# A change to a kernel

A Trainium2 kernel in Tile. Each change is traced through the code before it is run; then its result is given, and at the end why.

## The inputs

From the reference program:

~~~python
D_MODEL = 1024
BATCH = 1
SEQ = 512
DEPTH = 2
HEAD_DIM = 64
HEADS_PER_GROUP = 8
DILATION_GROUPS = ((128, 1), (512, 4), (2048, 16))
N_GROUPS = len(DILATION_GROUPS)
N_ATTN_HEADS = N_GROUPS * HEADS_PER_GROUP
QKV_WIDTH = N_ATTN_HEADS * HEAD_DIM
ATTN_OUT = HEADS_PER_GROUP * HEAD_DIM
CONV_WIDTH = D_MODEL
CONV_K = 3
D_FF = ((8 * D_MODEL // 3) + 127) // 128 * 128
IN_WIDTH = 3 * QKV_WIDTH + 3 * CONV_WIDTH + 2 * D_MODEL
NUM_BUCKETS = 32
MAX_DISTANCE = 2048
BLOCK = 128
N_SUB = 3
EPS = 1e-6
NEG_INF = -1e30
kernel_name = "hybrid_macaron_conv_dilated_attn"
_drawn_inputs = setup_inputs
def setup_inputs(seed: int = 0) -> dict:
    key = jax.random.key(seed)
    ks = jax.random.split(key, 16)
    f32 = jnp.float32
    def nrm(k, shape, fan_in):
        return jax.random.normal(k, shape, f32) * (fan_in ** -0.5)
    return {
        "x": jax.random.normal(ks[0], (BATCH, SEQ, D_MODEL), f32),
        "c": jax.random.normal(ks[1], (BATCH, D_MODEL), f32),
        "ada_w": nrm(ks[2], (DEPTH, D_MODEL, N_SUB * 3 * D_MODEL), D_MODEL),
        "ada_b": 0.02 * jax.random.normal(ks[3], (DEPTH, N_SUB * 3 * D_MODEL), f32),
        "norm_g": 1.0 + 0.05 * jax.random.normal(ks[4], (DEPTH, N_SUB, D_MODEL), f32),
        "ffn_w_gate": nrm(ks[5], (DEPTH, 2, D_MODEL, D_FF), D_MODEL),
        "ffn_w_up": nrm(ks[6], (DEPTH, 2, D_MODEL, D_FF), D_MODEL),
        "ffn_w_down": nrm(ks[7], (DEPTH, 2, D_FF, D_MODEL), D_FF),
        "w_in": nrm(ks[8], (DEPTH, D_MODEL, IN_WIDTH), D_MODEL),
        "conv_w": nrm(ks[9], (DEPTH, CONV_K, CONV_WIDTH), CONV_K),
        "w_conv_out": nrm(ks[10], (DEPTH, CONV_WIDTH, D_MODEL), CONV_WIDTH),
        "w_attn_out": nrm(ks[11], (DEPTH, ATTN_OUT, D_MODEL), ATTN_OUT),
        "w_o": nrm(ks[12], (DEPTH, D_MODEL, D_MODEL), D_MODEL),
        "rel_bias": 0.5 * jax.random.normal(ks[13], (NUM_BUCKETS, N_ATTN_HEADS), f32),
        "final_g": 1.0 + 0.05 * jax.random.normal(ks[14], (D_MODEL,), f32),
    }
def setup_inputs(seed=0):
    import zlib
    import numpy as np
    out = dict(_drawn_inputs(seed))
    spreads = {}
    factors = {}
    for name, (base, spread) in spreads.items():
        noise = np.random.default_rng([zlib.crc32(name.encode()), seed]).standard_normal(out[name].shape)
        drawn = base * np.exp(spread * noise) if base else spread * noise
        out[name] = __import__('jax').numpy.asarray(drawn.astype(out[name].dtype))
    for name, factor in factors.items():
        out[name] = (out[name] * factor).astype(out[name].dtype)
    return out
~~~

## The kernel

This version passes the check below.

~~~python
from contextlib import ExitStack
import numpy as np
import concourse.bass as bass
import concourse.tile as tile
from concourse import mybir
from concourse._compat import with_exitstack
from concourse.masks import make_identity
F32 = mybir.dt.float32
F32R = mybir.dt.float32r
AF = mybir.ActivationFunctionType
ALU = mybir.AluOpType
AX = mybir.AxisListType
P = 128
D = 1024
S = 512
NC = D // P
DEPTH = 2
DFF = 2816
QKV = 1536
EPS = 1e-6
NEG = -1e30
BUCKETS = 32
MAX_DISTANCE = 2048
DILATIONS = (1, 4, 16)
C_Q, C_K, C_V, C_B, C_C, C_H, C_GC, C_GA = 0, 1536, 3072, 4608, 5632, 6656, 7680, 8704
FF_PARTS = ((0, 6), (6, 12), (12, 16), (16, 19), (19, 22))
LAST = 3
YLEN = 384
N_R, N_F, RAWS = 36, 25, 4
AHEAD = 4
CONV_STEPS = (4, 8)
RATE_FIRST, RATE_FFN, RATE_MIX = 0.8, 0.4, 0.2
def bucket_rows():
    exact = BUCKETS // 2
    out = np.zeros((BUCKETS + 1, 3, YLEN), np.float32)
    for g, dil in enumerate(DILATIONS):
        for y in range(YLEN):
            delta = 255 - y
            if g == 0:
                ok, dist = 0 <= delta <= 128, delta
            elif g == 1:
                ok, dist = 0 <= delta <= 127, delta * 4
            else:
                ok, dist = 0 <= delta <= 127 and delta % 4 == 0, delta * 4
            if not ok:
                out[BUCKETS, g, y] = NEG
                continue
            d = np.maximum(np.array([dist]), 1).astype(np.float32)
            large = exact + (np.log(d / exact) / np.log(MAX_DISTANCE / exact) * (BUCKETS - exact)).astype(np.int32)
            large = np.minimum(large, BUCKETS - 1)
            out[int(np.where(dist < exact, dist, large)[0]), g, y] = 1.0
    return out.reshape(BUCKETS + 1, 3 * YLEN)
class Slots:
    def __init__(self, buf, n):
        self.buf, self.free = buf, list(range(n))
    def take(self, n=1):
        for i in self.free:
            if all(i + j in self.free for j in range(n)):
                for j in range(n):
                    self.free.remove(i + j)
                return Slot(self, i, n)
        raise ValueError("no slot is free")
class Slot:
    def __init__(self, home, i, n):
        self.home, self.i, self.n = home, i, n
        self.ap = home.buf[:, i] if n == 1 else home.buf[:, i:i + n].rearrange("p a b -> p (a b)")
    def give(self):
        self.home.free += range(self.i, self.i + self.n)
@with_exitstack
def trunk(ctx: ExitStack, tc: tile.TileContext, x, c, ada_w, ada_b, norm_g, ffn_w_gate, ffn_w_up, ffn_w_down,
          w_in, conv_w, w_conv_out, w_attn_out, w_o, rel_bias, final_g, buckets, out):
    nc = tc.nc
    V, A, T, G = nc.vector, nc.scalar, nc.tensor, nc.gpsimd
    const = ctx.enter_context(tc.tile_pool(name="const", bufs=1))
    wp = ctx.enter_context(tc.tile_pool(name="wp", bufs=3))
    sp = ctx.enter_context(tc.tile_pool(name="sp", bufs=2))
    ps = ctx.enter_context(tc.tile_pool(name="ps", bufs=1, space=bass.MemoryType.PSUM))
    dr = ctx.enter_context(tc.tile_pool(name="dr", bufs=1, space=bass.MemoryType.DRAM))
    R = Slots(const.tile([P, N_R, S], F32R, name="slots_r"), N_R)
    F = Slots(const.tile([P, N_F, S], F32, name="slots_f"), N_F)
    BANKS = {"mm": 4, "at": 2, "o": 2}
    def bank(tag):
        return ps.tile([P, S], F32, tag=tag, bufs=BANKS[tag], name=tag)
    turn = [0]
    def any_bank():
        turn[0] += 1
        return bank(("mm", "mm", "at", "mm", "mm", "o", "at", "o")[turn[0] % 8])
    def f(ap):
        return ap.bitcast(F32)
    def sub(out_, a, b):
        V.tensor_tensor(out_, a, b, op=ALU.subtract)
    attending = []
    modulating = {"gen": None, "rate": 0.0, "due": 0.0}
    now = [0]
    def tick():
        now[0] += 1
        if modulating["gen"] is not None:
            modulating["due"] += modulating["rate"]
            while modulating["due"] >= 1.0:
                modulating["due"] -= 1.0
                next(modulating["gen"], None)
        for s in list(attending):
            if s["at"] > now[0]:
                continue
            wait = next(s["gen"], None)
            if wait is None:
                attending.remove(s)
            elif wait:
                s["at"] = now[0] + wait
                return
    def finish_attending():
        while attending:
            tick()
    def modulate(*gens):
        def one_by_one():
            for rate, g in gens:
                modulating["rate"] = rate
                yield from g
        modulating.update(gen=one_by_one(), rate=1.0, due=0.0)
    def finish_modulating():
        for _ in modulating["gen"]:
            pass
    def load(*srcs):
        raw = wp.tile([P, 8, 2 * P], F32, tag="raw", bufs=RAWS, name="raw")
        col = 0
        for s in srcs:
            kc, n = s.shape[0] // P, s.shape[1]
            nc.sync.dma_start(raw[:, :kc, col:col + n], s.rearrange("(k p) m -> p k m", p=P))
            col += n
        return raw
    class Unit:
        def __init__(self, raw, kc, col):
            self.raw, self.kc, self.col = raw, kc, col
            self.parts = {}
        def split(self, part=None, eng=None):
            for i in range(-(-self.kc // 4)) if part is None else (part,):
                if i in self.parts:
                    continue
                n = min(4, self.kc - 4 * i)
                hi, lo = R.take(), R.take()
                src = self.raw[:, 4 * i:4 * i + n, self.col:self.col + P]
                hv, lv = (s.ap[:, :n * P].rearrange("p (k m) -> p k m", m=P) for s in (hi, lo))
                A.copy(hv, src)
                (eng or V).tensor_tensor(lv, src, f(hv), op=ALU.subtract)
                self.parts[i] = hi, lo
        def __call__(self, k):
            hi, lo = self.parts[k // 4]
            c_ = slice(k % 4 * P, k % 4 * P + P)
            return hi.ap[:, c_], lo.ap[:, c_]
        def give(self):
            for pair in self.parts.values():
                for s in pair:
                    s.give()
    def halves_of(raw, kc):
        return [Unit(raw, kc, 0), Unit(raw, kc, P)]
    count = [0]
    def step(dst, w, xs, cols, first, last, ticks=True):
        (hi, lo), (xh, xl) = w, xs
        T.matmul(dst, hi, xh[:, cols], start=first, stop=False)
        T.matmul(dst, hi, xl[:, cols], start=False, stop=False)
        T.matmul(dst, lo, xh[:, cols], start=False, stop=last)
        count[0] += 1
        if ticks and count[0] % 2 == 0:
            tick()
    ALL = slice(0, S)
    HALF = (slice(0, S // 2), slice(S // 2, S))
    def project(jobs, rhs, kc):
        for _, u in jobs:
            u.split()
        for k in range(kc):
            for dst, u in jobs:
                step(dst, u(k), rhs(k), ALL, k == 0, k == kc - 1)
        for _, u in jobs:
            u.give()
    ident = const.tile([P, P], F32, name="ident")
    make_identity(nc, ident)
    ones = const.tile([P, 1], F32, name="ones")
    G.memset(ones, 1.0)
    minus_half = const.tile([P, 4], F32, name="minus_half")
    G.memset(minus_half, -0.5)
    xT = const.tile([P, NC, S], F32, name="xT")
    hh = const.tile([P, NC, S], F32R, name="hh")
    hl = const.tile([P, NC, S], F32R, name="hl")
    def h(k):
        return hh[:, k], hl[:, k]
    vec = const.tile([P, 2 * 72 + 112], F32, name="vec")
    V_C, V_N, V_CW, V_F = 144, 152, 200, 248
    def rows(srcs, col):
        n = sum(s.shape[0] for s in srcs)
        st = sp.tile([P, P], F32, tag="rows", bufs=2, name="rows")
        at = 0
        for s in srcs:
            nc.scalar.dma_start(st[at:at + s.shape[0]], s)
            at += s.shape[0]
        def end():
            pt = bank("at")
            T.transpose(pt[:, :n], st[:n], ident[:n, :n])
            V.tensor_copy(vec[:, col:col + n], pt[:, :n])
        return end
    mods, ready = {}, set()
    def mod(l, s, j):
        if (l, s, j) not in mods:
            mods[l, s, j] = const.tile([P, NC], F32, name=f"mod{l}{s}{j}")
        return mods[l, s, j]
    def modulation_end(l, s, j, dst, src, k):
        n = dst.shape[1]
        b = l * 72 + s * 24 + j * 8 + k
        V.tensor_tensor(dst, src, vec[:, b:b + n], op=ALU.add)
        if j == 1:
            g = V_N + l * 24 + s * 8 + k
            V.scalar_tensor_tensor(dst, dst, 1.0, vec[:, g:g + n], op0=ALU.add, op1=ALU.mult)
        elif j == 2 and s != 1:
            V.tensor_scalar(dst, dst, 0.5, None, op0=ALU.mult)
    def weighted(acc, w, k):
        if k == 0:
            V.tensor_scalar(acc, w, cs[:, 0:1], None, op0=ALU.mult)
        else:
            V.scalar_tensor_tensor(acc, w, cs[:, k:k + 1], acc, op0=ALU.mult, op1=ALU.add)
    def partition_sums(acc):
        flat = F.take()
        V.transpose(flat.ap, acc)
        part = sp.tile([P, 16], F32, tag="part", bufs=2, name="part")
        V.tensor_reduce(part, flat.ap.rearrange("p (j i) -> p j i", i=32), op=ALU.add, axis=AX.X)
        flat.give()
        four = sp.tile([32, 4, 16], F32, tag="four", bufs=2, name="four")
        for a in range(4):
            G.tensor_copy(four[:, a], part[32 * a:32 * a + 32])
        one = sp.tile([32, 16], F32, tag="one", bufs=2, name="one")
        V.tensor_reduce(one, four.rearrange("p a j -> p j a"), op=ALU.add, axis=AX.X)
        dot = sp.tile([P, 4], F32, tag="dot", bufs=2, name="dot")
        for a in range(4):
            G.tensor_copy(dot[32 * a:32 * a + 32], one.rearrange("p (k a) -> p a k", a=4)[:, a])
        return dot
    def modulation(l, s, j):
        m = mod(l, s, j)
        ahead = []
        def fetch(n):
            if n < 2 * NC:
                w = F.take()
                col = s * 3 * D + j * D + n // NC * S
                nc.sync.dma_start(w.ap, ada_w[l, n % NC * P:(n % NC + 1) * P, col:col + S])
                ahead.append(w)
        for n in range(AHEAD):
            fetch(n)
        for half in range(2):
            acc_slot = F.take()
            acc = acc_slot.ap
            for k in range(NC):
                w = ahead.pop(0)
                weighted(acc, w.ap, k)
                w.give()
                fetch(half * NC + k + AHEAD)
                yield
            yield
            dot = partition_sums(acc)
            acc_slot.give()
            yield
            modulation_end(l, s, j, m[:, 4 * half:4 * half + 4], dot, 4 * half)
            if half:
                ready.add((l, s, j))
            yield
    def rstd_of(st, n, eng=V):
        w = sp.tile([P, 4, 4], F32, tag="rs", bufs=3, name="rs")
        ms, q, e = (w[:, k, :n] for k in range(3))
        eng.tensor_scalar(ms, st, 1.0 / D, EPS, op0=ALU.mult, op1=ALU.add)
        G.tensor_tensor(q, ms, minus_half[:, :n], op=ALU.pow)
        G.tensor_tensor(e, q, q, op=ALU.mult)
        G.tensor_tensor(e, e, ms, op=ALU.mult)
        G.tensor_scalar(e, e, -0.5, 1.5, op0=ALU.mult, op1=ALU.add)
        G.tensor_tensor(q, q, e, op=ALU.mult)
        return q
    def broadcast(q, n):
        rb = bank("at")
        for r in range(n):
            T.transpose(rb[:, r * P:(r + 1) * P], q[:, r:r + 1].to_broadcast([P, P]), ident)
        return rb
    def modulated(l, s, k, rb, cols):
        a, b = mods[l, s, 1][:, k:k + 1], mods[l, s, 0][:, k:k + 1]
        n = cols.stop - cols.start
        t, u = F.take(), F.take()
        V.tensor_tensor(t.ap[:, :n], xT[:, k, cols], rb[:, :n], op=ALU.mult)
        A.activation(hh[:, k, cols], t.ap[:, :n], AF.Identity, bias=b, scale=a)
        if k % 2:
            G.tensor_scalar(u.ap[:, :n], t.ap[:, :n], a, b, op0=ALU.mult, op1=ALU.add)
        else:
            A.activation(u.ap[:, :n], t.ap[:, :n], AF.Identity, bias=b, scale=a)
        sub(hl[:, k, cols], u.ap[:, :n], f(hh[:, k, cols]))
        t.give()
        u.give()
    def residual(m, acc, gate, cols=ALL):
        V.scalar_tensor_tensor(xT[:, m, cols], acc, gate[:, m:m + 1], xT[:, m, cols], op0=ALU.mult, op1=ALU.add)
    class Norm:
        def __init__(self, half):
            self.cols, self.sq = HALF[half], []
        def add(self, m):
            s = F.take()
            sq = s.ap[:, :S // 2]
            A.activation(sq, xT[:, m, self.cols], AF.Square)
            if 0 < m < NC - 2:
                acc = self.sq[0].ap[:, :S // 2]
                G.tensor_tensor(acc, acc, sq, op=ALU.add)
                s.give()
            else:
                self.sq.append(s)
        def rstd(self):
            st = bank("at")
            for r in range(2):
                for n, s in enumerate(self.sq):
                    T.matmul(st[:, r:r + 1], s.ap[:, r * P:(r + 1) * P], ones, start=n == 0, stop=n == len(self.sq) - 1)
            for s in self.sq:
                s.give()
            return rstd_of(st[:, :2], 2)
    class Last:
        def __init__(self, src):
            rows_ = src.rearrange("(k p) m -> p k m", p=P)
            raws = []
            for k, n in ((0, 2), (2, 1)):
                raw = wp.tile([P, 8, 2 * P], F32, tag="raw", bufs=RAWS, name="raw")
                raws.append(raw.rearrange("p a b -> p (a b)")[:, :n * D].rearrange("p (k m) -> p k m", k=n))
                nc.sync.dma_start(raws[-1], rows_[:, k:k + n])
            self.slots, self.units = [], []
            for m in range(0, NC, 2):
                mine = [R.take() for _ in range(3)]
                self.slots += mine
                third = mine[2].ap.rearrange("p (i t m) -> p i t m", i=2, t=2)
                for i in range(2):
                    v = mine[i].ap.rearrange("p (t k m) -> p t k m", t=2, k=2)
                    for raw, hi, lo in ((raws[0], v[:, 0], v[:, 1]),
                                        (raws[1], third[:, i, 0:1], third[:, i, 1:2])):
                        w = raw[:, :, (m + i) * P:(m + i + 1) * P]
                        A.copy(hi, w)
                        sub(lo, w, f(hi))
                    self.units.append(((v[:, 0, 0], v[:, 1, 0]), (v[:, 0, 1], v[:, 1, 1]),
                                       (third[:, i, 0], third[:, i, 1])))
        def __call__(self, m, k):
            return self.units[m][k]
        def give(self):
            for s in self.slots:
                s.give()
    def finish(src, rhs, gate, norms, hook, done=None):
        w = Last(src)
        for half in range(2):
            for j in range(4):
                pd = bank("o" if half else "mm")
                for i in range(2):
                    for k in range(LAST):
                        step(pd[:, HALF[i]], w(2 * j + i, k), rhs(k), HALF[half], k == 0, k == LAST - 1, ticks=False)
                if half:
                    hook(j)
                for m in (2 * j, 2 * j + 1):
                    residual(m, pd[:, HALF[m % 2]], gate, HALF[half])
                    norms[half].add(m)
                for m in (2 * j, 2 * j + 1):
                    if done:
                        done(m, half)
        w.give()
    def boundary(src, rhs, gate, l, s, units):
        norms = Norm(0), Norm(1)
        rb = {}
        def hook(j):
            if j == 0:
                rb["q"] = norms[0].rstd()
            elif j == 1:
                rb[0] = broadcast(rb["q"], 2)
            else:
                modulated(l, s, j - 2, rb[0], HALF[0])
        for u in units:
            u.split()
        finish(src, rhs, gate, norms, hook)
        dsts = [bank("mm") for _ in units]
        for half in range(2):
            for k in range(NC):
                if half or k > 1:
                    modulated(l, s, k, rb[half], HALF[half])
                for dst, u in zip(dsts, units):
                    step(dst[:, HALF[half]], u(k), h(k), HALF[half], k == 0, k == NC - 1, ticks=False)
                if not half and k == 0:
                    rb["q"] = norms[1].rstd()
                elif not half and k == 2:
                    rb[1] = broadcast(rb["q"], 2)
        for u in units:
            u.give()
        return dsts
    def down(src, rhs, kc, sub_layer):
        for j in range(4):
            raw = load(src[:, 2 * j * P:(2 * j + 2) * P])
            if j == 0:
                while sub_layer not in ready:
                    next(modulating["gen"])
            gate = mods[sub_layer]
            jobs = [(any_bank(), u) for u in halves_of(raw, kc)]
            project(jobs, rhs, kc)
            for i, (pd, _) in enumerate(jobs):
                residual(2 * j + i, pd, gate)
    def gate_up(l, i):
        held = {}
        def get(m):
            if m not in held:
                g, u = (halves_of(load(w[l, i][:, m * P:(m + 2) * P]), NC) for w in (ffn_w_gate, ffn_w_up))
                held[m], held[m + 1] = (g[0], u[0]), (g[1], u[1])
            return held.pop(m)
        get.held = held
        return get
    def ffn(l, i, get, first):
        acts = {}
        def swiglu(m, pg, pu):
            t = F.take()
            A.activation(t.ap, pg, AF.Silu)
            V.tensor_tensor(t.ap, t.ap, pu, op=ALU.mult)
            hi, lo = R.take(), R.take()
            A.copy(hi.ap, t.ap)
            sub(lo.ap, t.ap, f(hi.ap))
            t.give()
            acts[m] = hi, lo
        def up(part):
            for m in range(*part):
                if m < len(first):
                    pg, pu = first[m]
                else:
                    g, u = get(m)
                    pg, pu = any_bank(), any_bank()
                    project([(pg, g)], h, NC)
                    project([(pu, u)], h, NC)
                swiglu(m, pg, pu)
        def rhs(lo):
            return lambda k: (acts[lo + k][0].ap, acts[lo + k][1].ap)
        def down_part(part):
            lo, hi = part
            down(ffn_w_down[l, i][lo * P:hi * P], rhs(lo), hi - lo, (l, 2 * i, 2))
            for m in range(lo, hi):
                for s in acts.pop(m):
                    s.give()
        for part in FF_PARTS[:-2]:
            up(part)
            down_part(part)
        up(FF_PARTS[-2])
        up(FF_PARTS[-1])
        down_part(FF_PARTS[-2])
        lo, hi = FF_PARTS[-1]
        def give():
            for m in range(lo, hi):
                for s in acts.pop(m):
                    s.give()
        return ffn_w_down[l, i][lo * P:hi * P], rhs(lo), mods[l, 2 * i, 2], give
    def blocks(ap):
        return ap.rearrange("p (r b i) -> p r b i", r=4, b=4)
    def stored(ap, g):
        if g:
            return blocks(ap)
        return ap.rearrange("p (b r i) -> p r b i", r=4, b=4)
    def exchanged(dst, src):
        for a in range(4):
            for b in range(4):
                G.tensor_copy(dst[32 * b:32 * b + 32, a], src[32 * a:32 * a + 32, b])
    def attention_biases(hp):
        nat, sb0, sb = F.take(), F.take(), F.take()
        nv, b0 = (s.ap.rearrange("p (e y) -> p e y", e=2) for s in (nat, sb0))
        for r in range(4):
            nc.sync.dma_start(nv[32 * r:32 * r + 32], bass.AP(
                tensor=toe.tensor, offset=toe.offset + (2 * hp) * P * YLEN + r * (YLEN - 1) + 127,
                ap=[[4 * (YLEN - 1), 32], [P * YLEN, 2], [1, 256]]))
        for e in range(2):
            G.tensor_copy(b0[:, e].rearrange("p (k r i) -> p k r i", k=2, r=4),
                          nv[:, e].rearrange("p (k i r) -> p k r i", k=2, r=4))
        nat.give()
        bias = [b0]
        bv = sb.ap.rearrange("p (g e y) -> p g e y", g=2, e=2)
        for g in (1, 2):
            nc.sync.dma_start(bv[:, g - 1], bass.AP(
                tensor=toe.tensor, offset=toe.offset + (8 * g + 2 * hp) * P * YLEN + 255,
                ap=[[YLEN - 1, P], [P * YLEN, 2], [1, P]]))
            bias.append(bv[:, g - 1].rearrange("p e y -> p (e y)"))
        return bias, (sb0, sb)
    def attention(hp, box, outs):
        def has(*names):
            return all(n in box and now[0] >= box[n][0] + 4 for n in names)
        def columns(name):
            return sp.tile([P, 4, 2], F32, tag=name, bufs=2, name=name)
        bias, bias_slots = attention_biases(hp)
        mx = [columns(f"mx{g}") for g in range(3)]
        mx0 = columns("mx0x")
        lg = {}
        for g in range(3):
            while not has(("q", g), ("k", g)):
                yield 0
            qh, ql = (s.ap for s in box["q", g][1])
            kh, kl = (s.ap.rearrange("p (e k) -> p e k", e=2) for s in box["k", g][1])
            def scores(dst, qs, ks):
                T.matmul(dst, qh[:, qs], kh[:, :, ks], start=True, stop=False)
                T.matmul(dst, qh[:, qs], kl[:, :, ks], start=False, stop=False)
                T.matmul(dst, ql[:, qs], kh[:, :, ks], start=False, stop=True)
            for t in range(2 if g else 4):
                pd = bank("at")
                s = F.take()
                lg[g, t] = s
                if g:
                    for i in range(2):
                        qs = slice((2 * t + i) * P, (2 * t + i + 1) * P)
                        scores(pd[:, i * 256:(i + 1) * 256], qs, qs)
                    dst, src = (a.rearrange("p (r y) -> p r y", r=2) for a in (s.ap, pd))
                    b = bias[g][:, None, :].to_broadcast([P, 2, 256])
                    top, keys = mx[g][:, 2 * t:2 * t + 2].rearrange("p r e -> p (r e)"), P
                    n = S
                else:
                    keys = 2 * P if t else P
                    n = 2 * keys
                    scores(pd[:, :n], slice(t * P, (t + 1) * P), slice((t + 1) * P - keys, (t + 1) * P))
                    dst, src = (a[:, :n].rearrange("p (e y) -> p e y", e=2) for a in (s.ap, pd))
                    b = bias[0][:, :, 256 - keys:]
                    top = mx[0][:, t]
                V.scalar_tensor_tensor(dst, src, 0.125, b, op0=ALU.mult, op1=ALU.add)
                V.tensor_reduce(top, s.ap[:, :n].rearrange("p (a y) -> p a y", y=keys), op=ALU.max, axis=AX.X)
                yield 1
            for n in "qk":
                for s in box[n, g][1]:
                    s.give()
            if g == 0:
                exchanged(mx0, mx[0])
        for s in bias_slots:
            s.give()
        top, ng0 = columns("top"), columns("ng0")
        V.tensor_tensor(top, mx[1], mx[2], op=ALU.max)
        V.tensor_tensor(top, top, mx0, op=ALU.max)
        V.tensor_scalar(top, top, -1.0, None, op0=ALU.mult)
        exchanged(ng0, top)
        while not has(("v", 0)):
            yield 0
        vf = box["v", 0][1]
        pv = bank("at")
        for k in range(4):
            T.transpose(pv[:, k * P:(k + 1) * P], vf.ap[:, k * P:(k + 1) * P], ident)
        vh, vl = R.take(), R.take()
        A.copy(vh.ap, pv)
        sub(vl.ap, pv, f(vh.ap))
        vf.give()
        yield 1
        while not has(("v", 1), ("v", 2)):
            yield 0
        def values(g, kb):
            if g == 0:
                return (s.ap[:, kb * P:kb * P + P] for s in (vh, vl))
            c_ = kb % 2 * 256 + hp % 2 * P
            return (s.ap[:, c_:c_ + P] for s in box["v", g][1][kb // 2])
        sums = [columns(f"sm{g}") for g in range(3)]
        sums0 = columns("sm0x")
        po = [bank("o"), bank("o")]
        first = [True, True]
        def exps(g, t):
            if g:
                todo = [(lg[g, t].ap[:, i * P:(i + 1) * P], 2 * t + i // 2, i % 2) for i in range(4)]
            else:
                todo = []
                for b in ((0, 1), (2,), (3,), ())[t]:
                    n = 2 * P if b else P
                    todo += [(lg[0, b].ap[:, e * n:(e + 1) * n], b, e) for e in range(2)]
            mine = top if g else ng0
            for ap, k, e in todo:
                A.activation(ap, ap, AF.Exp, bias=mine[:, k, e:e + 1], accum_out=sums[g][:, k, e:e + 1])
        def probs_t(g, t):
            pt = bank("at")
            n = S
            if g:
                for i in range(4):
                    T.transpose(pt[:, i * P:(i + 1) * P], lg[g, t].ap[:, i * P:(i + 1) * P], ident)
                lg.pop((g, t)).give()
            else:
                nb = 2 if t < 3 else 1
                n = nb * 256
                p5 = pt[:, :n].rearrange("p (r e b i) -> p e b r i", r=4, e=2, b=nb)
                for e in range(2):
                    own = lg[0, t].ap[:, e * 256 + 128:e * 256 + 256] if t else lg[0, 0].ap[:, e * P:(e + 1) * P]
                    T.transpose(p5[:, e, 0], own, ident)
                    if nb == 2:
                        T.transpose(p5[:, e, 1], lg[0, t + 1].ap[:, e * 256:e * 256 + 128], ident)
                lg.pop((0, t)).give()
            th, tl = R.take(), R.take()
            A.copy(th.ap[:, :n], pt[:, :n])
            sub(tl.ap[:, :n], pt[:, :n], f(th.ap[:, :n]))
            return th, tl
        def weigh(g, t, probs):
            th, tl = (s.ap for s in probs)
            def add(bk, dst, kb, ph, pl):
                vh, vl = values(g, kb)
                for a, b in ((vh, ph), (vh, pl), (vl, ph)):
                    T.matmul(dst, a, b, start=first[bk], stop=True, skip_group_check=True)
                    first[bk] = False
            for i in range(2):
                if g:
                    c_ = slice(i * 256, (i + 1) * 256)
                    add(t, po[t][:, c_], 2 * t + i, th[:, c_], tl[:, c_])
                else:
                    n = 64 if t < 3 else 32
                    c_ = slice(i * 4 * n, (i + 1) * 4 * n)
                    dst = po[i].rearrange("p (a q) -> p a q", a=4)[:, :, 32 * t:32 * t + n]
                    add(i, dst, t, *(a[:, c_].rearrange("p (a q) -> p a q", a=4) for a in (th, tl)))
            for s in probs:
                s.give()
        items = [(g, t) for g in (1, 2) for t in range(2)] + [(0, t) for t in range(4)]
        probs = {}
        for i in range(len(items) + 2):
            if i < len(items):
                exps(*items[i])
            if 0 <= i - 1 < len(items):
                probs[i - 1] = probs_t(*items[i - 1])
            if i >= 2:
                weigh(*items[i - 2], probs.pop(i - 2))
            yield 1
            if i == len(items) - 1:
                exchanged(sums0, sums[0])
        spent = [vh, vl]
        if hp % 2:
            spent += [s for g in (1, 2) for pair in box["v", g][1] for s in pair]
        for s in spent:
            s.give()
        V.tensor_tensor(sums[1], sums[1], sums[2], op=ALU.add)
        V.tensor_tensor(sums[1], sums[1], sums0, op=ALU.add)
        V.reciprocal(sums[1], sums[1])
        wide = F.take()
        V.tensor_copy(wide.ap.rearrange("p (a i) -> p a i", a=8),
                      sums[1].rearrange("p r e -> p (r e)")[:, :, None].to_broadcast([P, 8, 64]))
        yield 2
        pi = bank("at")
        for k in range(4):
            T.transpose(pi[:, k * P:(k + 1) * P], wide.ap[:, k * P:(k + 1) * P], ident)
        wide.give()
        o = F.take()
        A.copy(o.ap, pi)
        for e in range(2):
            hs = slice(64 * e, 64 * e + 64)
            for t in range(2):
                ov = o.ap[hs, 256 * t:256 * t + 256].rearrange("p (r q) -> p r q", r=2)
                V.tensor_tensor(ov, ov, po[t][hs].rearrange("p (r e q) -> p r e q", r=2, e=2)[:, :, e], op=ALU.mult)
        outs[hp] = o
        yield 1
    def proj(u, tag="mm"):
        pd = bank(tag)
        project([(pd, u)], h, NC)
        return pd
    def qk_columns(hp):
        return [(n, g, c_ + g * 512 + hp * P) for g in range(3) for n, c_ in (("q", C_Q), ("k", C_K))]
    def w_units(l, *cols):
        return halves_of(load(*(w_in[l][:, c_:c_ + P] for c_ in cols)), NC)[:len(cols)]
    def w_pair(w, m, kc=NC):
        return halves_of(load(w[:, m * P:(m + 2) * P]), kc)
    def mixer_first(l):
        cols = qk_columns(0)
        return w_units(l, cols[0][2], cols[1][2]) + w_units(l, cols[2][2], cols[3][2])
    def mixer(l, first):
        outs = {}
        conv = []
        space = R.take(8)
        padded = Slots(R.buf[:, space.i:space.i + 8], 8)
        for i in range(8):
            hs = slice(64, P) if i % 2 == 0 else slice(0, 64)
            G.memset(f(padded.buf[hs, i]), 0.0)
        def deliver(box, n, g, pd):
            if n == "v":
                s = F.take()
                A.copy(stored(s.ap, g), blocks(pd))
                box[n, g] = now[0], s
                return
            if n == "q":
                hi, lo = R.take(), R.take()
                A.copy(stored(hi.ap, g), blocks(pd))
                sub(stored(lo.ap, g), blocks(pd), f(stored(hi.ap, g)))
                box[n, g] = now[0], (hi, lo)
                return
            hi, lo = padded.take(2), padded.take(2)
            for e in range(2):
                hs = slice(64 * e, 64 * e + 64)
                dh, dl = (stored(s.ap[hs, e * S:(e + 1) * S], g) for s in (hi, lo))
                src = blocks(pd[hs])
                A.copy(dh, src)
                sub(dl, src, f(dh))
            box[n, g] = now[0], (hi, lo)
        def conv_pair(m):
            uu = []
            for i, u in enumerate(w_pair(w_in[l], C_C // P + m)):
                pd = proj(u)
                s = F.take()
                A.copy(s.ap, pd)
                uu.append(s)
                yield
            for i, u in enumerate(w_pair(w_in[l], C_H // P + m)):
                pd = proj(u)
                s, y = uu[i], F.take()
                V.tensor_tensor(s.ap, s.ap, pd, op=ALU.mult)
                u4, y4 = (a.ap.rearrange("p (r i) -> p r i", r=4) for a in (s, y))
                w = [vec[:, v:v + 1] for v in (V_CW + l * 24 + t * 8 + m + i for t in range(3))]
                V.tensor_scalar(y.ap, s.ap, w[2], None, op0=ALU.mult)
                def tap(o, a, t):
                    V.scalar_tensor_tensor(o, a, w[t], o, op0=ALU.mult, op1=ALU.add)
                tap(y4[:, 1:4], u4[:, 0:3], 1)
                tap(y4[:, 0, 1:], u4[:, 3, :-1], 1)
                tap(y4[:, 2:4], u4[:, 0:2], 0)
                tap(y4[:, 0:2, 1:], u4[:, 2:4, :-1], 0)
                s.give()
                conv.append(y)
                yield
            for i, u in enumerate(w_pair(w_in[l], C_B // P + m)):
                pd = proj(u)
                V.tensor_tensor(conv[m + i].ap, conv[m + i].ap, pd, op=ALU.mult)
                yield
        def values_turned(g, hp):
            raw = load(w_in[l][:, C_V + g * 512 + hp * P:C_V + g * 512 + (hp + 2) * P])
            banks = [bank("mm"), bank("mm")]
            for k in range(NC):
                if k % 2 == 0:
                    hi, lo = R.take(), R.take()
                    src = raw[:, k:k + 2].rearrange("p k m -> p (k m)")
                    A.copy(hi.ap, src)
                    sub(lo.ap, src, f(hi.ap))
                wh, wl = (s.ap[:, k % 2 * 256:k % 2 * 256 + 256] for s in (hi, lo))
                for r in range(4):
                    xh, xl = (a[:, r * P:(r + 1) * P] for a in h(k))
                    dst = banks[r // 2][:, HALF[r % 2]]
                    for n, (a, b) in enumerate(((xh, wh), (xl, wh), (xh, wl))):
                        T.matmul(dst, a, b, start=k == 0 and r % 2 == 0 and n == 0, stop=True, skip_group_check=True)
                tick()
                if k % 2:
                    hi.give()
                    lo.give()
            got = []
            for pd in banks:
                hi, lo = R.take(), R.take()
                A.copy(hi.ap, pd)
                sub(lo.ap, pd, f(hi.ap))
                got.append((hi, lo))
            for i in range(2):
                boxes[hp + i]["v", g] = now[0], got
        boxes = [{} for _ in range(4)]
        convs = (None for m in range(0, NC, 2) for _ in conv_pair(m))
        for hp in range(4):
            box = boxes[hp]
            attending.append({"gen": attention(hp, box, outs), "at": 0})
            cols = qk_columns(hp)
            done = 0
            if hp == 0:
                for (n, g, _), pd in zip(cols, first):
                    deliver(box, n, g, pd)
                done = len(first)
            for j in range(done, len(cols), 2):
                for (n, g, _), u in zip(cols[j:j + 2], w_units(l, *(c_[2] for c_ in cols[j:j + 2]))):
                    deliver(box, n, g, proj(u, "o" if hp == 0 else "mm"))
            if hp % 2 == 0:
                for i, u in enumerate(w_pair(w_in[l], C_V // P + hp)):
                    deliver(boxes[hp + i], "v", 0, proj(u))
                for g in (1, 2):
                    values_turned(g, hp)
            for _ in range(CONV_STEPS[hp % 2]):
                next(convs)
        def gates(col, m):
            got = []
            for u in w_pair(w_in[l], col // P + m):
                pd = proj(u)
                s = F.take()
                A.activation(s.ap, pd, AF.Sigmoid)
                got.append(s)
            return got
        def split(s):
            hi, lo = R.take(), R.take()
            A.copy(hi.ap, s.ap)
            sub(lo.ap, s.ap, f(hi.ap))
            s.give()
            return hi, lo
        y = gates(C_GC, 0)
        finish_attending()
        space.give()
        zz = [split(s) for s in conv]
        for m in range(0, NC, 2):
            if m:
                y += gates(C_GC, m)
            for i, u in enumerate(w_pair(w_conv_out[l], m)):
                pd = any_bank()
                project([(pd, u)], lambda k: (zz[k][0].ap, zz[k][1].ap), NC)
                V.tensor_tensor(y[m + i].ap, y[m + i].ap, pd, op=ALU.mult)
        for pair in zz:
            for s in pair:
                s.give()
        oo = [split(outs[hp]) for hp in range(4)]
        merged = []
        for m in range(0, NC, 2):
            ga = gates(C_GA, m)
            for i, u in enumerate(w_pair(w_attn_out[l], m, 4)):
                pd = any_bank()
                project([(pd, u)], lambda k: (oo[k][0].ap, oo[k][1].ap), 4)
                g, t = ga[i], y[m + i]
                V.tensor_tensor(g.ap, g.ap, pd, op=ALU.mult)
                V.tensor_tensor(t.ap, t.ap, g.ap, op=ALU.add)
                g.give()
                merged.append(split(t))
        for pair in oo:
            for s in pair:
                s.give()
        def rhs(k):
            return merged[k][0].ap, merged[k][1].ap
        n = NC - LAST
        down(w_o[l][:n * P], rhs, n, (l, 1, 2))
        for k in range(n):
            for s in merged[k]:
                s.give()
        def give():
            for k in range(n, NC):
                for s in merged[k]:
                    s.give()
        return w_o[l][n * P:], lambda k: rhs(n + k), mods[l, 1, 2], give
    toe = dr.tile([24, P, YLEN], F32, name="toe")
    def bias_rows():
        tab = sp.tile([BUCKETS + 1, 24], F32, tag="tab", bufs=1, name="tab")
        V.memset(tab[BUCKETS:], 1.0)
        nc.sync.dma_start(tab[:BUCKETS], rel_bias)
        for g in range(3):
            bk, row = F.take(), F.take()
            nc.sync.dma_start(bk.ap[:BUCKETS + 1, :YLEN], buckets[:, g * YLEN:(g + 1) * YLEN])
            yield
            pt = bank("at")
            T.matmul(pt[:8, :YLEN], tab[:, 8 * g:8 * g + 8], bk.ap[:BUCKETS + 1, :YLEN], start=True, stop=True)
            bk.give()
            V.tensor_copy(row.ap[:8, :YLEN], pt[:8, :YLEN])
            yield
            nc.sync.dma_start(toe[8 * g:8 * g + 8], row.ap[:8, None, :YLEN].to_broadcast([8, P, YLEN]))
            row.give()
            yield
    x_rows = x[0].rearrange("(i r) d -> r i d", r=4)
    o_rows = out[0].rearrange("(i r) d -> r i d", r=4)
    warm = const.tile([P, 1], F32, name="warm")
    A.activation(warm, ones, AF.Silu)
    xin = [F.take(2) for _ in range(4)]
    for r in range(2):
        nc.sync.dma_start(xin[r].ap, x_rows[r])
    c_rows = rows([c.rearrange("b (k p) -> (b k) p", p=P), norm_g.rearrange("l s (k p) -> (l s k) p", p=P),
          conv_w.rearrange("l t (k p) -> (l t k) p", p=P), final_g.rearrange("(k p) -> k p", p=P)], V_C)
    for r in range(2, 4):
        nc.sync.dma_start(xin[r].ap, x_rows[r])
    b_rows = rows([ada_b[0].rearrange("(k p) -> k p", p=P)], 0)
    cs = const.tile([P, NC], F32, name="cs")
    ada_in = {}
    def ada_load(k):
        s = F.take(4)
        v = s.ap.rearrange("p (k m) -> p k m", k=NC)
        for j in range(2):
            col = (1 - j) * D + k * P
            nc.sync.dma_start(v[:, :, j * P:(j + 1) * P],
                              ada_w[0][:, col:col + P].rearrange("(k p) m -> p k m", p=P))
        ada_in[k] = s, v
    early = {}
    def early_load(w, m, *parts):
        if (w.name, m) not in early:
            early[w.name, m] = wp.tile([P, 8, 2 * P], F32, tag="raw", bufs=RAWS, name="raw")
        raw = early[w.name, m]
        for k in parts:
            src = w[0, 0][k * P:(k + 4) * P, m * P:(m + 2) * P]
            nc.sync.dma_start(raw[:, k:k + 4], src.rearrange("(k p) m -> p k m", p=P))
        return halves_of(raw, NC)
    ada_load(0)
    early_load(ffn_w_gate, 0, 0)
    early_load(ffn_w_up, 0, 0)
    ada_load(1)
    g0, u0 = early_load(ffn_w_gate, 0, 4), early_load(ffn_w_up, 0, 4)
    ssq = const.tile([P, 4], F32, name="ssq")
    q = []
    for r in range(4):
        A.activation(hl[:, 0:2].rearrange("p a b -> p (a b)"), xin[r].ap, AF.Square, accum_out=ssq[:, r:r + 1])
        q.append(rstd_of(ssq[:, r:r + 1], 1, G))
        for g in range(2):
            pt = bank("mm")
            for k in range(4):
                T.transpose(pt[:, k * P:(k + 1) * P], xin[r].ap[:, (4 * g + k) * P:(4 * g + k + 1) * P], ident)
            dst, src = xT[:, 4 * g:4 * g + 4, r * P:(r + 1) * P], pt.rearrange("p (k i) -> p k i", k=4)
            if g:
                A.copy(dst, src)
            else:
                V.tensor_copy(dst, src)
        xin[r].give()
        if r == 1:
            c_rows()
            A.activation(cs, vec[:, V_C:V_C + NC], AF.Silu)
            b_rows()
    rb = bank("at")
    for r in range(4):
        T.transpose(rb[:, r * P:(r + 1) * P], q[r].to_broadcast([P, P]), ident)
    rbs = F.take()
    A.copy(rbs.ap, rb)
    ada_load(2)
    banks = [bank("mm") for _ in range(4)] + [bank("o") for _ in range(2)]
    units = [g0[0], u0[0], g0[1], u0[1]]
    sc, sh = mod(0, 0, 1), mod(0, 0, 0)
    LAG = 3
    def prepare(k):
        s, v = ada_in.pop(k)
        acc = F.take()
        pair = [acc.ap[:, :256], acc.ap[:, 256:]]
        for j in range(NC):
            a = pair[j % 2]
            if j < 2:
                V.tensor_scalar(a, v[:, j], cs[:, j:j + 1], None, op0=ALU.mult)
            else:
                weighted(a, v[:, j], j)
        s.give()
        V.tensor_tensor(pair[0], pair[0], pair[1], op=ALU.add)
        pm = bank("at")
        for j in range(2):
            T.matmul(pm[:, j:j + 1], acc.ap[:, j * P:(j + 1) * P], ones, start=True, stop=True)
        acc.give()
        modulation_end(0, 0, 1, sc[:, k:k + 1], pm[:, 0:1], k)
        modulation_end(0, 0, 0, sh[:, k:k + 1], pm[:, 1:2], k)
        t, u = F.take(), F.take()
        (V if k else G).tensor_tensor(t.ap, xT[:, k], rbs.ap, op=ALU.mult)
        A.activation(hh[:, k], t.ap, AF.Identity, bias=sh[:, k:k + 1], scale=sc[:, k:k + 1])
        A.activation(u.ap, t.ap, AF.Identity, bias=sh[:, k:k + 1], scale=sc[:, k:k + 1])
        G.tensor_tensor(hl[:, k], u.ap, f(hh[:, k]), op=ALU.subtract)
        t.give()
        u.give()
    prepare(0)
    for u in units:
        u.split(0, G)
    for k in range(NC + LAG):
        if k + 1 < NC:
            prepare(k + 1)
        if k == 0:
            for u in units:
                u.split(1, V)
            g2 = early_load(ffn_w_gate, 2, 0, 4)
            u2 = early_load(ffn_w_up, 2, 0, 4)
        elif k == 1:
            units += [g2[0], u2[0]]
            for u, eng in zip(units[4:], (V, G)):
                u.split(0, eng)
                u.split(1, eng)
        if k + 3 < NC:
            ada_load(k + 3)
        for group, kk in ((slice(0, 4), k), (slice(4, 6), k - LAG)):
            if not 0 <= kk < NC:
                continue
            for part in range(3):
                for dst, u in zip(banks[group], units[group]):
                    T.matmul(dst, u(kk)[part == 1], h(kk)[part == 2], start=kk == 0 and part == 0,
                             stop=kk == NC - 1 and part == 2)
    rbs.give()
    for u in units:
        u.give()
    get = gate_up(0, 0)
    get.held[3] = g2[1], u2[1]
    first = list(zip(banks[0::2], banks[1::2]))
    rows([ada_b[1].rearrange("(k p) -> k p", p=P)], 72)()
    for l in range(DEPTH):
        gens = [(RATE_FIRST, modulation(l, 0, 2))] if l == 0 else []
        modulate(*gens, *((RATE_FFN, g) for g in [modulation(l, 1, 1), modulation(l, 1, 0),
                                                    *([bias_rows()] if l == 0 else []), modulation(l, 1, 2)]))
        src, rhs, gate, give = ffn(l, 0, get, first)
        finish_modulating()
        banks = boundary(src, rhs, gate, l, 1, mixer_first(l))
        give()
        modulate(*((RATE_MIX, modulation(l, 2, j)) for j in (1, 0)))
        src, rhs, gate, give = mixer(l, banks)
        finish_modulating()
        get = gate_up(l, 1)
        banks = boundary(src, rhs, gate, l, 2, [u for m in range(2) for u in get(m)])
        give()
        gens = [(RATE_FFN, modulation(l + 1, 0, j)) for j in (1, 0, 2)] if l + 1 < DEPTH else []
        modulate((RATE_FFN, modulation(l, 2, 2)), *gens)
        src, rhs, gate, give = ffn(l, 1, get, [banks[0:2], banks[2:4]])
        finish_modulating()
        if l + 1 < DEPTH:
            get = gate_up(l + 1, 0)
            banks = boundary(src, rhs, gate, l + 1, 0, [u for m in range(2) for u in get(m)])
            give()
            first = [banks[0:2], banks[2:4]]
    norms = Norm(0), Norm(1)
    scaled = {}
    q = {}
    def done(m, half):
        s = scaled.setdefault(m, F.take() if not half else None)
        V.tensor_scalar(s.ap[:, HALF[half]], xT[:, m, HALF[half]], vec[:, V_F + m:V_F + m + 1], None, op0=ALU.mult)
    def row_block(r, rs):
        ot = F.take(2)
        for g in range(2):
            pt = bank("mm")
            for k in range(4):
                T.transpose(pt[:, k * P:(k + 1) * P], scaled[4 * g + k].ap[:, r * P:(r + 1) * P], ident)
            if g:
                V.tensor_scalar(ot.ap[:, S:], pt, rs, None, op0=ALU.mult)
            else:
                A.mul(ot.ap[:, :S], pt, rs)
        nc.sync.dma_start(o_rows[r], ot.ap)
        ot.give()
    def hook(j):
        if j == 0:
            q[0] = norms[0].rstd()
        elif j > 1:
            row_block(j - 2, q[0][:, j - 2:j - 1])
    finish(src, rhs, gate, norms, hook, done)
    q[1] = norms[1].rstd()
    for r in range(2):
        row_block(2 + r, q[1][:, r:r + 1])
_INS = ["x", "c", "ada_w", "ada_b", "norm_g", "ffn_w_gate", "ffn_w_up", "ffn_w_down", "w_in", "conv_w",
        "w_conv_out", "w_attn_out", "w_o", "rel_bias", "final_g"]
def kernel(**inputs):
    import concourse.bacc as bacc
    from concourse.bass_utils import run_bass_kernel_spmd
    nc = bacc.Bacc("TRN2", target_bir_lowering=False, num_devices=1)
    arrays, args = {}, []
    for name in [*_INS, "buckets"]:
        a = bucket_rows() if name == "buckets" else np.ascontiguousarray(inputs[name])
        arrays[f"in_{name}_dram"] = a
        args.append(nc.dram_tensor(f"in_{name}_dram", a.shape, mybir.dt.from_np(a.dtype), kind="ExternalInput").ap())
    args.append(nc.dram_tensor("out_0_dram", (1, S, D), F32, kind="ExternalOutput").ap())
    with tile.TileContext(nc) as tc:
        trunk(tc, *args)
    r = run_bass_kernel_spmd(nc, [arrays], core_ids=[0])
    return r.results[0]["out_0_dram"]
~~~

## The check

Each version is built for the chip and then run in the instruction-level simulator with its race detector on. The run must end, and the outputs must be finite and agree with the reference within bounds. A version can fail by a data race, a semaphore race, a deadlock, NaN or inf, wrong values, a read of memory that it has not written, or a refusal by the build. The simulator fills memory that was never written with NaN and refuses most reads of bytes that still belong to an earlier tile. Tile gives a tile its slot at its first write; tiles of one tag take their slots in the order in which the code first writes them, while other ready work may be reordered; a deadlock over slots is found when the kernel is built.

## Change 1, to the kernel above

~~~diff
--- before.py
+++ after.py
@@ -26,7 +26,7 @@
 FF_PARTS = ((0, 6), (6, 12), (12, 16), (16, 19), (19, 22))
 LAST = 3
 YLEN = 384
-N_R, N_F, RAWS = 36, 25, 4
+N_R, N_F, RAWS = 36, 29, 4
 AHEAD = 4
 CONV_STEPS = (4, 8)
 RATE_FIRST, RATE_FFN, RATE_MIX = 0.8, 0.4, 0.2
~~~

### Trace

1. The diff has one hunk. `N_R, N_F, RAWS = 36, 25, 4` becomes `36, 29, 4`. Only `N_F` moves. It is read in `F = Slots(const.tile([P, N_F, S], F32, name="slots_f"), N_F)`, so the tile "slots_f" in pool `const` becomes [128, 29, 512] in fp32 and the free list becomes 0..28. No semaphore, PSUM bank, DMA or tag is edited.

2. First question: does the slot bookkeeping stay in range? `self.free` is `list(range(n))` with n = 29, and the tile's middle dimension is also 29, so index 28 is its last row. `take(4)` accepts i only if i..i+3 are all free, so no span passes row 28. `give` returns `range(self.i, self.i + self.n)`, the same indices that were taken. No access leaves the tile.

3. Does the new order of slots change any data? First trips: the four `xin` tiles `F.take(2)` get 0-1, 2-3, 4-5, 6-7. `ada_load(0)` gets 8-11 and `ada_load(1)` gets 12-15, in both versions. In the x loop, `xin[r].give()` appends 0-1, 2-3, 4-5, 6-7 behind 16..28 instead of 16..24. `rbs = F.take()` then gets 16, as before.
`ada_load(2)` gets 17-20, as before. Inside `prepare(0)`, `acc` takes 21, and later takes may land on 25..28 where they formerly reused older rows. Each holder writes its span before reading it: `ada_load` by DMA, `acc` by the j < 2 `tensor_scalar`, `t` and `u` by full-width operations. Tile tracks accesses to the one tile, so reuse of a row is ordered whichever row is chosen. With more rows `take` can only fail less often. This part holds.

4. The remaining question is space. The tile grows by 4 × 512 × 4 = 8192 bytes per partition, which is not small, so the total is added up in bytes per partition, small tiles padded to 32 bytes.
Pool `const`:
- slots_r: 36 × 2048 = 73728
- slots_f: 29 × 2048 = 59392 (formerly 51200)
- xT, hh, hl: 3 × 8 × 2048 = 49152
- ident 512; vec (2·72 + 112 = 256 columns) 1024
- mods: 2 × 3 × 3 = 18 tiles of 32 bytes = 576
- ones, minus_half, warm, cs, ssq: 5 × 32 = 160

Sum: 184544.

5. Pool `wp`: tag "raw" is [P, 8, 256] fp32 = 8192 bytes, with `bufs=RAWS` = 4, so 32768.
Pool `sp`:
- rows 2 × 512 = 1024
- part 2 × 64 = 128
- four 2 × 256 = 512 (32 partitions, yet the bytes are reserved on all)
- one 2 × 64 = 128
- dot 2 × 32 = 64
- rs 3 × 64 = 192
- ten `columns` tags (mx0, mx1, mx2, mx0x, top, ng0, sm0, sm1, sm2, sm0x) of 2 × 32 = 640
- tab 96

Sum: 2784. The pool `dr` holds `toe` in DRAM and `ps` is PSUM, so neither counts.

6. Total: 184544 + 32768 + 2784 = 220096 bytes. The Trainium skill's SBUF page gives 224 KiB active per partition on trn2, less 16 KiB for the DMA descriptor scratch, about 208 KiB = 212992 bytes usable. The new total is 7104 bytes over. The version before has 220096 − 8192 = 211904, which is 1088 bytes under. So the passing kernel agrees with this limit, and not even one more 2048-byte row would have fitted.

7. Could any buffer overlap another in time and so save the 7104 bytes? `const`, `wp` and `sp` are all entered through `ctx.enter_context` at the top of `trunk` and stay open to its end, so all three pools are live together. Every tag keeps its own slots, and the slots_f tile alone takes its full 59392 bytes, whether or not all rows are ever taken. Nothing frees the space.
Could the scratch be left unreserved because every `dma_start` is issued from `nc.sync` or `nc.scalar`? The page describes the 16 KiB as a carveout of the size table, not as something that depends on GpSimd DMAs in the kernel. Only if it were not reserved would 229376 bytes hold the total. The allocator's own lines are not printed, so that is the one remaining doubt.

8. Weighing: indices, slot reuse and ordering hold. The one fault is the SBUF sum, 220096 against 212992, and it is met when the kernel is built, before anything runs, on every schedule. The forecast is that the build refuses the kernel for lack of SBUF space.

Verdict before the run: the build refuses it (chance of passing: 4 in 100).

### Result

The version was refused by the build.

~~~text
ValueError: Not enough space for pool "wp" with 32 kb per partition, max_allocated=0 in MemoryType.SB. There was 27.625 kb per partition left
  Pool allocated at kernel.py:75
  line 1009, in kernel: trunk(tc, *args)
~~~

## Trying a fix

Steps 4 to 6 found it: after `const`, with slots_f at 29 rows, 27.625 kb remain, while "wp" needs 32 kb for four raw tiles. `sp` must fit too. Dropping one raw buffer returns the 8192 bytes that the four new rows cost and keeps N_F at 29.

~~~diff
--- before.py
+++ after.py
@@ -27,5 +27,5 @@
 LAST = 3
 YLEN = 384
-N_R, N_F, RAWS = 36, 29, 4
+N_R, N_F, RAWS = 36, 29, 3
 AHEAD = 4
 CONV_STEPS = (4, 8)
~~~

"wp" becomes 24 kb, leaving 3.625 kb for `sp`, which needs 2784 bytes; the total equals the passing version's. The new risk is a deadlock over "raw". At most two raw tiles still await a split at once: `g2` and `u2`, a gate/up pair, the two of `mixer_first`, or the pair in `Last`. `CONV_STEPS` is even, so `conv_pair` stops with both halves split. Every reuse waits only for earlier code, and the F spans still fit at startup. Chance of passing: 94 in 100.

The patched version passed the check.

The pass confirms that the pools fit with `N_F` at 29 that three raw buffers build without a deadlock over slots, and that the simulator finds no race; the patched version was not run on a chip. The patch cures the fault for the check and keeps all four new F rows. It gives up the fourth raw buffer, so a load may wait for an earlier split. No other line needs mending.

## Why change 1 failed

The rule is a space limit. The Trainium skill's SBUF page gives about 208 KiB per partition as usable. Pools that are open together share it. Before the change, 25 rows kept the sum of `const`, `wp` and `sp` just below that limit; nothing else protected these lines.

On a chip. The build refuses this version, so no program exists and nothing reaches a chip.

The trace in hindsight. Steps 4 to 6 decided it: the pools were summed in bytes and set against 212992.

The sums 184544, 32768 and 2784 hold as arithmetic, and 32768 is the message's 32 kb. The message's 27.625 kb is 28288 bytes; with step 4's 184544 that makes about 212,800 usable, a little below 212992, so the page's about 208 KiB is a rounded figure. So the margins of 7104 and 1088 in step 6 are approximate.

Step 3's "can only fail less often" is unproved as a general claim, since first-fit runs of `take(2)` and `take(4)` can fragment. In the patched version, which has 29 rows, every `take` succeeded.

Step 7's doubt about the scratch rested on allocator lines that are not printed; the refusal settles that the space was not there. The overlap sought in step 7 does not exist between pools, but the patched version shows that a tag's own buffer count could supply the bytes.

To carry over. When a constant enlarges a tile that lives for the whole kernel, add up every SBUF pool open at the same time, in bytes per partition with tags times bufs, against about 208 KiB; the pool that is refused may be a different one from the pool that grew.
